# Seven handshake semaphores of the MoE item loop start from a base count of one, with their waits offset to match

A Trainium2 kernel in raw Bass, reviewed for correctness before it was run.

## The reference

~~~python
import jax, jax.numpy as jnp
from jax import lax
import numpy as np
D_MODEL = 1024
BATCH = 1
SEQ = 256
DEPTH = 2
N_MIXERS = 2
N_A = (DEPTH + 1) // 2
N_B = DEPTH // 2
EPS = 1e-6
MLA_HEADS = 16
MLA_Q_LORA = 384
MLA_KV_LORA = 256
MLA_NOPE = 64
MLA_ROPE = 32
MLA_V = 64
MLA_IN = MLA_Q_LORA + MLA_KV_LORA + MLA_ROPE
ROPE_THETA = 10000.0
Q_BLOCK = 128
HG_HEADS = 8
HG_DK = 128
HG_DV = D_MODEL // HG_HEADS
HG_WIDTH = HG_HEADS * HG_DK
HG_VWIDTH = HG_HEADS * HG_DV
HG_IN = 2 * HG_WIDTH + 2 * HG_VWIDTH
HG_CHUNK = 64
D_FF = 3584
N_EXPERTS = 8
TOP_K = 2
D_FF_EXPERT = 3584
kernel_name = 'hybrid_mla_hgrn2_moe'
def rms_norm(x, g):
    xf = x.astype(jnp.float32)
    y = xf * lax.rsqrt(jnp.mean(xf * xf, axis=-1, keepdims=True) + EPS)
    return (y * g.astype(jnp.float32)).astype(x.dtype)
def rope_tables(positions):
    inv_freq = ROPE_THETA ** (-jnp.arange(0, MLA_ROPE, 2, dtype=jnp.float32) / MLA_ROPE)
    ang = positions.astype(jnp.float32)[..., None] * inv_freq
    return jnp.cos(ang), jnp.sin(ang)
def apply_rope(x, cos, sin):
    xf = x.astype(jnp.float32)
    half = MLA_ROPE // 2
    x1, x2 = xf[..., :half], xf[..., half:]
    return jnp.concatenate([x1 * cos - x2 * sin, x2 * cos + x1 * sin], axis=-1).astype(x.dtype)
def causal_latent_attention(qn, qr, kn, kr, v):
    B, S, H, _ = qn.shape
    nb = S // Q_BLOCK
    scale = (MLA_NOPE + MLA_ROPE) ** -0.5
    qn_b = qn.reshape(B, nb, Q_BLOCK, H, MLA_NOPE).transpose(1, 0, 2, 3, 4)
    qr_b = qr.reshape(B, nb, Q_BLOCK, H, MLA_ROPE).transpose(1, 0, 2, 3, 4)
    key_idx = jnp.arange(S)
    def block(args):
        qn_i, qr_i, blk = args
        s = (jnp.einsum('bqhd,bkhd->bhqk', qn_i, kn)
             + jnp.einsum('bqhr,bkr->bhqk', qr_i, kr)).astype(jnp.float32) * scale
        q_idx = blk * Q_BLOCK + jnp.arange(Q_BLOCK)
        mask = key_idx[None, :] <= q_idx[:, None]
        s = jnp.where(mask, s, -jnp.inf)
        p = jax.nn.softmax(s, axis=-1).astype(v.dtype)
        return jnp.einsum('bhqk,bkhd->bqhd', p, v)
    out = lax.map(block, (qn_b, qr_b, jnp.arange(nb)))
    return out.transpose(1, 0, 2, 3, 4).reshape(B, S, H * MLA_V)
def mla_mixer(hn, cos, sin, w_in, q_norm_g, w_q_up, kv_norm_g, w_kv_up, w_o):
    B, S, _ = hn.shape
    proj = hn @ w_in
    c_q = proj[..., :MLA_Q_LORA]
    c_kv = proj[..., MLA_Q_LORA:MLA_Q_LORA + MLA_KV_LORA]
    k_r = proj[..., MLA_Q_LORA + MLA_KV_LORA:]
    q = (rms_norm(c_q, q_norm_g) @ w_q_up).reshape(B, S, MLA_HEADS, MLA_NOPE + MLA_ROPE)
    qn, qr = q[..., :MLA_NOPE], q[..., MLA_NOPE:]
    qr = apply_rope(qr, cos[:, :, None, :], sin[:, :, None, :])
    kr = apply_rope(k_r, cos, sin)
    kv = (rms_norm(c_kv, kv_norm_g) @ w_kv_up).reshape(B, S, MLA_HEADS, MLA_NOPE + MLA_V)
    kn, v = kv[..., :MLA_NOPE], kv[..., MLA_NOPE:]
    o = causal_latent_attention(qn, qr, kn, kr, v)
    return o @ w_o
def hgrn2_chunked(q, k, v, log_f):
    B, S, H, dk = q.shape
    dv = v.shape[-1]
    C = HG_CHUNK
    N = S // C
    to_chunks = lambda a: a.reshape(B, N, C, H, a.shape[-1]).transpose(0, 3, 1, 2, 4)
    q, k, v, log_f = to_chunks(q), to_chunks(k), to_chunks(v), to_chunks(log_f)
    b = jnp.cumsum(log_f, axis=3)
    b_last = b[:, :, :, -1:, :]
    qd = q * jnp.exp(b)
    kd = k * jnp.exp(-b)
    A = jnp.einsum('bhnck,bhnsk->bhncs', qd, kd)
    tril = jnp.tril(jnp.ones((C, C), dtype=bool))
    A = jnp.where(tril, A, 0.0)
    o_intra = jnp.einsum('bhncs,bhnsv->bhncv', A, v)
    kv = jnp.einsum('bhnsk,bhnsv->bhnkv', k * jnp.exp(b_last - b), v)
    decay = jnp.exp(b_last[:, :, :, 0, :])
    def step(state, inp):
        d, kv_n = inp
        return d[..., None] * state + kv_n, state
    _, s_prev = lax.scan(step, jnp.zeros((B, H, dk, dv), jnp.float32),
                         (jnp.moveaxis(decay, 2, 0), jnp.moveaxis(kv, 2, 0)))
    s_prev = jnp.moveaxis(s_prev, 0, 2)
    o = o_intra + jnp.einsum('bhnck,bhnkv->bhncv', qd, s_prev)
    return o.transpose(0, 2, 3, 1, 4).reshape(B, S, H, dv)
def hgrn2_mixer(hn, lb, w_in, out_norm_g, w_o):
    B, S, _ = hn.shape
    proj = hn @ w_in
    q = proj[..., :HG_WIDTH]
    f_pre = proj[..., HG_WIDTH:2 * HG_WIDTH]
    i_in = proj[..., 2 * HG_WIDTH:2 * HG_WIDTH + HG_VWIDTH]
    g = proj[..., 2 * HG_WIDTH + HG_VWIDTH:]
    heads_k = lambda a: a.astype(jnp.float32).reshape(B, S, HG_HEADS, HG_DK)
    heads_v = lambda a: a.astype(jnp.float32).reshape(B, S, HG_HEADS, HG_DV)
    lb = lb.astype(jnp.float32).reshape(HG_HEADS, HG_DK)
    f = lb + (1.0 - lb) * jax.nn.sigmoid(heads_k(f_pre))
    log_f = jnp.log(f)
    k = 1.0 - f
    o = hgrn2_chunked(heads_k(q) * HG_DK ** -0.5, k, heads_v(i_in), log_f)
    o = rms_norm(o, out_norm_g) * jax.nn.silu(heads_v(g))
    return o.reshape(B, S, HG_VWIDTH).astype(hn.dtype) @ w_o
def swiglu(t, w_gate, w_up, w_down):
    return (jax.nn.silu(t @ w_gate) * (t @ w_up)) @ w_down
def moe_ffn(hn, router, w_gate, w_up, w_down):
    B, S, D = hn.shape
    t = hn.reshape(B * S, D)
    logits = (t @ router).astype(jnp.float32)
    vals, idx = lax.top_k(logits, TOP_K)
    w = jax.nn.softmax(vals, axis=-1)
    gate = jnp.sum(jax.nn.one_hot(idx, N_EXPERTS, dtype=jnp.float32) * w[..., None], axis=1)
    gate = gate.astype(t.dtype)
    y = jnp.zeros_like(t)
    for e in range(N_EXPERTS):
        y = y + gate[:, e:e + 1] * swiglu(t, w_gate[e], w_up[e], w_down[e])
    return y.reshape(B, S, D)
def _w(key, shape, fan_in):
    return jax.random.normal(key, shape, jnp.float32) * (fan_in ** -0.5)
def _gain(key, shape):
    return 1.0 + 0.02 * jax.random.normal(key, shape, jnp.float32)
def setup_inputs(seed: int = 0) -> dict:
    key = jax.random.key(seed)
    ks = jax.random.split(key, 26)
    x = jax.random.normal(ks[0], (BATCH, SEQ, D_MODEL), jnp.float32)
    offset = jax.random.randint(ks[1], (BATCH, 1), 0, 1024, dtype=jnp.int32)
    positions = jnp.arange(SEQ, dtype=jnp.int32)[None, :] + offset
    return {
        'x': x,
        'positions': positions,
        'mix_norm': _gain(ks[2], (DEPTH, D_MODEL)),
        'ffn_norm': _gain(ks[3], (DEPTH, D_MODEL)),
        'final_norm': _gain(ks[4], (D_MODEL,)),
        'mla_w_in': _w(ks[5], (N_A, D_MODEL, MLA_IN), D_MODEL),
        'mla_q_norm': _gain(ks[6], (N_A, MLA_Q_LORA)),
        'mla_w_q_up': _w(ks[7], (N_A, MLA_Q_LORA, MLA_HEADS * (MLA_NOPE + MLA_ROPE)), MLA_Q_LORA),
        'mla_kv_norm': _gain(ks[8], (N_A, MLA_KV_LORA)),
        'mla_w_kv_up': _w(ks[9], (N_A, MLA_KV_LORA, MLA_HEADS * (MLA_NOPE + MLA_V)), MLA_KV_LORA),
        'mla_w_o': _w(ks[10], (N_A, MLA_HEADS * MLA_V, D_MODEL), MLA_HEADS * MLA_V),
        'hgrn_w_in': _w(ks[11], (N_B, D_MODEL, HG_IN), D_MODEL),
        'hgrn_lower_bounds': 0.5 * jax.random.normal(ks[12], (DEPTH, HG_WIDTH), jnp.float32),
        'hgrn_out_norm': _gain(ks[13], (N_B, HG_DV)),
        'hgrn_w_o': _w(ks[14], (N_B, HG_VWIDTH, D_MODEL), HG_VWIDTH),
        'ffn_w_gate': _w(ks[15], (N_A, D_MODEL, D_FF), D_MODEL),
        'ffn_w_up': _w(ks[16], (N_A, D_MODEL, D_FF), D_MODEL),
        'ffn_w_down': _w(ks[17], (N_A, D_FF, D_MODEL), D_FF),
        'moe_router': _w(ks[18], (N_B, D_MODEL, N_EXPERTS), D_MODEL),
        'moe_w_gate': _w(ks[19], (N_B, N_EXPERTS, D_MODEL, D_FF_EXPERT), D_MODEL),
        'moe_w_up': _w(ks[20], (N_B, N_EXPERTS, D_MODEL, D_FF_EXPERT), D_MODEL),
        'moe_w_down': _w(ks[21], (N_B, N_EXPERTS, D_FF_EXPERT, D_MODEL), D_FF_EXPERT),
    }
def reference(x, positions, mix_norm, ffn_norm, final_norm,
              mla_w_in, mla_q_norm, mla_w_q_up, mla_kv_norm, mla_w_kv_up, mla_w_o,
              hgrn_w_in, hgrn_lower_bounds, hgrn_out_norm, hgrn_w_o,
              ffn_w_gate, ffn_w_up, ffn_w_down,
              moe_router, moe_w_gate, moe_w_up, moe_w_down):
    cos, sin = rope_tables(positions)
    lb_all = jnp.cumsum(jax.nn.softmax(hgrn_lower_bounds.astype(jnp.float32), axis=0), axis=0)
    lb_all = lb_all - lb_all[0:1]
    h = x
    for i in range(DEPTH):
        j = i // N_MIXERS
        hn = rms_norm(h, mix_norm[i])
        if i % N_MIXERS == 0:
            h = h + mla_mixer(hn, cos, sin, mla_w_in[j], mla_q_norm[j], mla_w_q_up[j],
                              mla_kv_norm[j], mla_w_kv_up[j], mla_w_o[j])
        else:
            h = h + hgrn2_mixer(hn, lb_all[i], hgrn_w_in[j], hgrn_out_norm[j], hgrn_w_o[j])
        hn = rms_norm(h, ffn_norm[i])
        if i % 2 == 0:
            h = h + swiglu(hn, ffn_w_gate[j], ffn_w_up[j], ffn_w_down[j])
        else:
            h = h + moe_ffn(hn, moe_router[j], moe_w_gate[j], moe_w_up[j], moe_w_down[j])
    return rms_norm(h, final_norm)
_drawn_inputs = setup_inputs
def setup_inputs(seed=0):
    import zlib
    import numpy as np
    out = dict(_drawn_inputs(seed))
    spreads = {}
    factors = {}
    for name, (base, spread) in spreads.items():
        noise = np.random.default_rng([zlib.crc32(name.encode()), seed]).standard_normal(out[name].shape)
        drawn = base * np.exp(spread * noise) if base else spread * noise
        out[name] = __import__('jax').numpy.asarray(drawn.astype(out[name].dtype))
    for name, factor in factors.items():
        out[name] = (out[name] * factor).astype(out[name].dtype)
    return out
~~~

## The kernel before

This version passed the check below.

Parts that the change does not touch are left out, as marked.

~~~python
from contextlib import ExitStack
import numpy as np
import concourse.bass as bass
from concourse import mybir
F32 = mybir.dt.float32
F32R = mybir.dt.float32r
I32 = mybir.dt.int32
U32 = mybir.dt.uint32
ALU = mybir.AluOpType
ACT = mybir.ActivationFunctionType
AX = mybir.AxisListType
P = 128
D = 1024
SEQ = 256
TT = SEQ // P
KD = D // P
HALF = 512
EPS = 1e-6
HEADS, NOPE, ROPE, VD = 16, 64, 32, 64
QL, KVL = 384, 256
MLA_IN = QL + KVL + ROPE
QD = NOPE + ROPE
ROPE_THETA = 10000.0
HG, DK, CH = 8, 128, 64
NCH = SEQ // CH
FF = 3584
FB = FF // HALF
E = 8
RAW, SPLIT, CW = 6, 3, 2048
AHEAD = 2
NEG = -1e30
N_IN, N_QUP, N_KVUP, N_O = 3, 3, 2, 4
C_IN = 0
C_QUP = C_IN + N_IN
C_KVUP = C_QUP + N_QUP
C_O = C_KVUP + N_KVUP
C_FFN = C_O + N_O
C_DOWN = C_FFN + 4 * FB
C_HG = C_DOWN + 2 * FB
C_HGO = C_HG + 16
C_MOE = C_HGO + 4
PER_ITEM = 6 * FB
MAX_EXTRA = 3
MAX_ITEMS = E + MAX_EXTRA
# ... lines 45 to 61 left out
def item_chunks():
# ... lines 63 to 69 left out
    return out
def at_most(x, low=0):
    return x if x > low else low
def trunk(nc, w, out):
    ctx = ExitStack()
    def sb(name, shape, dt=F32, where=None):
        return (where or ctx).enter_context(nc.sbuf_tensor(name, shape, dt))
    def sem(name):
        return ctx.enter_context(nc.semaphore(name))
    with ctx:
# ... lines 80 to 91 left out
        bank = [ctx.enter_context(nc.psum_tensor(f"bank{i}", [P, HALF], F32)) for i in range(8)]
# ... lines 93 to 124 left out
        C_END = C_MOE + AHEAD + 1
# ... lines 126 to 756 left out
        with ph:
# ... lines 758 to 781 left out
            NC_ = SEQ // CH
# ... lines 783 to 1009 left out
                                else:
                                    for t in range(TT):
                                        last = mm3(bank[(0 if B < 6 else 4) + 2 * (B % 2) + t][:, :],
                                                   tok(hnT, kt, t), weights(c0 + q, k, 0, HALF, HALF),
                                                   kt == 0, kt == KD - 1)
                            last.then_inc(chunk_used, 1)
                    pe.wait_ge(kdec_ready, 1)
                    pe.wait_ge(vg_copied, 4)
                    for t in range(TT):
                        for g in range(2):
                            for a in range(4):
                                last = nc.tensor.transpose(bank[2 * t + g][:, a * P:(a + 1) * P],
                                                           g3[:, 4 * g + a, t * P:(t + 1) * P], ident[:])
                            last.then_inc(kdT_done, 1)
                    pe.wait_ge(kdT_copied, 6)
                    pe.wait_ge(vg_copied, 8)
                    pe.wait_ge(kd_ready, 1)
                    pe.wait_ge(qd_ready, 1)
                    def head_scores(i):
                        if i >= 2:
                            pe.wait_ge(a_ready, i - 1)
                            pe.wait_ge(state_ready, i - 1)
                        for t in range(TT):
                            last = nc.tensor.matmul(bank[i % 2][:, t * P:(t + 1) * P], g1[:, i, t * P:(t + 1) * P],
                                                    qd[:, i, t * P:(t + 1) * P], start=True, stop=True)
                        last.then_inc(a_done, 1)
                        hd = slice(i * DK, (i + 1) * DK)
                        for n, (kd, t) in enumerate(((kd_even, 0), (kd_odd, 0), (kd_even, 1))):
                            last = nc.tensor.matmul(bank[2 + i % 2][:, n * DK:(n + 1) * DK], kd[:, t, hd], v[:, t, hd],
                                                    start=True, stop=True)
                        last.then_inc(kv_done, 1)
                    head_scores(0)
                    for i in range(HG):
                        if i + 1 < HG:
                            head_scores(i + 1)
                        pe.wait_ge(a_ready, i + 1)
                        pe.wait_ge(state_ready, i + 1)
                        if i >= 2:
                            pe.wait_ge(o_copied, i - 1)
                        hd = slice(i * DK, (i + 1) * DK)
                        for t in range(TT):
                            ob = bank[4 + i % 2][:, t * DK:(t + 1) * DK]
                            nc.tensor.matmul(ob, att[:, i % 2, t * P:(t + 1) * P], v[:, t, hd], start=True, stop=True)
                            for half in range(2):
                                n = 2 * t + half
                                if n == 0:
                                    continue
                                last = nc.tensor.matmul(ob[half * CH:(half + 1) * CH, :],
                                                        qd[:, i, n * CH:(n + 1) * CH], state[:, i % 2, n - 1, :],
                                                        start=False, stop=True, skip_group_check=True)
                        last.then_inc(o_done, 1)
                    transpose_pe(o_sb, on_ready, lambda t: t + 1, nT_done)
                    pe.wait_ge(nT_lo_ready, 16)
                    pe.wait_ge(o_copied, HG)
                    out_proj_pe(C_HGO, 4, hnT)
        ph = ExitStack()
        with ph:
            rt_raw = sb("rt_raw", [P, KD, E], where=ph)
            rt_hi = sb("rt_hi", [P, KD, E], F32R, where=ph)
            rt_lo = sb("rt_lo", [P, KD, E], F32R, where=ph)
            logit = sb("logit", [P, TT, E], where=ph)
            top = sb("top", [P, TT, 8], where=ph)
            topi = sb("topi", [P, TT, 8], U32, where=ph)
            topf = sb("topf", [P, TT, 8], where=ph)
            sel = sb("sel", [P, TT, 2, E], where=ph)
            wts = sb("wts", [P, TT, 4], where=ph)
            gates = sb("gates", [P, TT, E], where=ph)
            chosen = sb("chosen", [P, TT, E], where=ph)
            slot = sb("slot", [P, TT, E], where=ph)
            count = sb("count", [P, E], where=ph)
            over = sb("over", [P, E], where=ph)
            rank = sb("rank", [P, E], where=ph)
            scratch = sb("scratch", [P, E], where=ph)
            iota_e = sb("iota_e", [P, E], where=ph)
            ones_e = sb("ones_e", [P, E], where=ph)
            iota_s = sb("iota_s", [P, P], where=ph)
            before = sb("before", [P, P], where=ph)
            ones = sb("ones", [P, P], where=ph)
            shift = sb("shift", [P, 16], where=ph)
            plan_f = sb("plan_f", [P, 16], where=ph)
            plan = sb("plan", [1, 16], I32, where=ph)
            slot_i = sb("slot_i", [P, TT], where=ph)
            onehot = sb("onehot", [P, TT, P], where=ph)
            onehotT = sb("onehotT", [P, SEQ], F32R, where=ph)
            xT_hi = sb("xT_hi", [P, KD, P], F32R, where=ph)
            xT_lo = sb("xT_lo", [P, KD, P], F32R, where=ph)
            silu2 = sb("silu2", [P, 2, HALF], where=ph)
            hid2 = sb("hid2", [P, 2, HALF], where=ph)
            hT_hi = sb("hT_hi", [P, 2, 4, P], F32R, where=ph)
            hT_lo = sb("hT_lo", [P, 2, 4, P], F32R, where=ph)
            y_hi = sb("y_hi", [P, D], F32R, where=ph)
            y_lo = sb("y_lo", [P, D], F32R, where=ph)
            rt_loaded = sem("rt_loaded")
            moe_const = sem("moe_const")
            rt_hi_ready = sem("rt_hi_ready")
            rt_lo_ready = sem("rt_lo_ready")
            logits_done = sem("logits_done")
            diff_ready = sem("diff_ready")
            e2_ready = sem("e2_ready")
            chosen_ready = sem("chosen_ready")
            places_done = sem("places_done")
            plan_ready = sem("plan_ready")
            slot_ready = sem("slot_ready")
            onehot_ready = sem("onehot_ready")
            gathered = sem("gathered")
            xT_hi_ready = sem("xT_hi_ready")
            xT_lo_ready = sem("xT_lo_ready")
            onehotT_done = sem("onehotT_done")
            onehotT_ready = sem("onehotT_ready")
            silu2_ready = sem("silu2_ready")
            hid2_ready = sem("hid2_ready")
            hT_done = sem("hT_done")
            hT_hi_ready = sem("hT_hi_ready")
            hT_lo_ready = sem("hT_lo_ready")
            y_hi_ready = sem("y_hi_ready")
            y_lo_ready = sem("y_lo_ready")
            scattered = sem("scattered")
            combined = sem("combined")
            out_stored = sem("out_stored")
            G, U_, T_, Y, X = (0, 1), 2, 3, (4, 5), (6, 7)
            TURN = 16 * PER_ITEM // RAW
            def n_items_on(eng):
                eng.wait_ge(plan_ready, 1)
                return eng.value_load(plan[0:1, 12:13], min_val=E, max_val=MAX_ITEMS)
            def expert_on(eng, i):
                return eng.value_load(plan[0:1, bass.ds(i, 1)], min_val=0, max_val=E - 1)
            with nc.Block() as block:
                @block.sync
                def _(sp):
                    def load(k, i, e):
                        c = C_MOE + k
                        sp.wait_ge(lo_ready, PER_ITEM * i + (c - RAW + 1))
                        nc.sync.dma_start(w_raw[:, c % RAW, :].rearrange("p (k n) -> p k n",
                                                                         k=2 if item[k][0] == "down" else 4),
                                          item_dram(k, e)).then_inc(raw_loaded[c % RAW], 16)
                    first = RAW + AHEAD + 1
                    with sp.Fori(0, E - 1) as i:
                        for k in range(first, PER_ITEM):
                            load(k, i, i)
                        for k in range(first):
                            load(k, i + 1, i + 1)
                    for k in range(first, PER_ITEM):
                        load(k, E - 1, E - 1)
                    n = n_items_on(sp)
                    with sp.If(n > E):
                        with sp.Fori(E, n) as i:
                            e = expert_on(sp, i)
                            for k in range(PER_ITEM):
                                load(k, i, e)
                    for k in range(AHEAD + 1):
                        load(k, n, 0)
                    for t in range(TT):
                        sp.wait_ge(hn_ready, 4 * TT + t + 1)
                        nc.sync.dma_start(out[0, t * P:(t + 1) * P, :], hn[:, t, :]).then_inc(out_stored, 16)
                    sp.wait_ge(out_stored, 16 * TT)
                @block.gpsimd
                def _(pool):
                    for tile, value in ((before, 1.0), (ones, 1.0), (ones_e, 1.0), (shift, 0.0), (plan_f, 0.0)):
                        pool_link(nc.gpsimd.memset(tile[:], value))
                    pool_link(nc.gpsimd.memset(shift[:, E:16], float(-P)))
                    pool_link(nc.gpsimd.affine_select(out=before[:], in_=before[:], compare_op=ALU.is_gt, fill=0.0,
                                                      base=0, pattern=[[1, P]], channel_multiplier=-1))
                    pool_link(nc.gpsimd.iota(iota_s[:], pattern=[[1, P]], base=0, channel_multiplier=0,
                                             allow_small_or_imprecise_dtypes=True))
                    nc.gpsimd.iota(iota_e[:], pattern=[[1, E]], base=0, channel_multiplier=0,
                                   allow_small_or_imprecise_dtypes=True).then_inc(moe_const, 1)
                @block.scalar
                def _(act):
                    nc.scalar.dma_start(rt_raw[:], w["moe_router"][0].rearrange("(k p) e -> p k e", p=P)
                                        ).then_inc(rt_loaded, 16)
                    load_gain(4, "final_norm", None)
                    act.wait_ge(h_added, 12)
                    norm_act(3)
                    transpose_act(nT_done, 16, nT_hi_ready)
                    act.wait_ge(rt_loaded, 16)
                    nc.scalar.activation(rt_hi[:], rt_raw[:], ACT.Copy).then_inc(rt_hi_ready, 1)
                    act.wait_ge(diff_ready, 1)
                    nc.scalar.activation(wts[:, :, 0:1], wts[:, :, 0:1], ACT.Exp).then_inc(e2_ready, 1)
                    def xT_act(item_no):
                        for g in range(2):
                            act.wait_ge(gathered, 2 * item_no + (g + 1))
                            nc.scalar.activation(xT_hi[:, 4 * g:4 * g + 4, :], bank4(X[g]), ACT.Copy
                                                 ).then_inc(xT_hi_ready, 1)
                    xT_act(0)
                    n = n_items_on(act)
                    with act.Fori(0, n) as i:
                        base, turn = PER_ITEM * i, TURN * i
                        def silu_of(b):
                            act.wait_ge(chunk_used, base + (C_MOE + (2 if b == 0 else 6 * b)))
                            act.wait_ge(hid2_ready, FB * i + at_most(b - 1))
                            nc.scalar.activation(silu2[:, b % 2, :], bank[G[b % 2]][:, :], ACT.Silu
                                                 ).then_inc(silu2_ready, 1)
                        def hT_of(b):
                            act.wait_ge(hT_done, FB * i + (b + 1))
                            if b >= 2:
                                act.wait_ge(chunk_used, base + (C_MOE + 6 * (b - 1) + 4))
                            else:
                                act.wait_ge(chunk_used, base + C_MOE)
                            nc.scalar.activation(hT_hi[:, b % 2, :, :], bank4(T_), ACT.Copy).then_inc(hT_hi_ready, 1)
                        for k in range(AHEAD + 1, PER_ITEM + AHEAD + 1):
                            split_hi(C_MOE + k, base, turn)
                            if k % 6 == 1 and k > 1 and k < PER_ITEM - 1:
                                silu_of(k // 6)
                                hT_of(k // 6 - 1)
                            elif k == 3:
                                silu_of(0)
                            elif k == 9:
                                act.wait_ge(onehotT_done, i + 1)
                                act.wait_ge(scattered, 4 * i)
                                nc.scalar.activation(onehotT[:], bank[T_][:, 0:SEQ], ACT.Copy
                                                     ).then_inc(onehotT_ready, 1)
                            elif k == PER_ITEM - 2:
                                hT_of(FB - 1)
                            elif k == PER_ITEM - 1:
                                xT_act(i + 1)
                            elif k == PER_ITEM + 1:
                                for g in range(2):
                                    act.wait_ge(chunk_used, base + (C_MOE + PER_ITEM))
                                    nc.scalar.activation(y_hi[:, g * HALF:(g + 1) * HALF], bank[Y[g]][:, :], ACT.Copy
                                                         ).then_inc(y_hi_ready, 1)
                    act.wait_ge(combined, 4 * n)
                    norm_act(4)
                @block.vector
                def _(dve):
                    norm_dve(3)
                    transpose_dve(16, nT_hi_ready, nT_lo_ready)
                    dve.wait_ge(rt_hi_ready, 1)
                    nc.vector.tensor_tensor(rt_lo[:], rt_raw[:], rt_hi[:].bitcast(F32), ALU.subtract
                                            ).then_inc(rt_lo_ready, 1)
                    dve.wait_ge(moe_const, 1)
                    dve.wait_ge(logits_done, 1)
                    dve_link(nc.vector.tensor_copy(logit[:], bank[4][:, 0:TT * E].rearrange(
                        "p (t e) -> p t e", t=TT)))
                    for t in range(TT):
                        dve_link(nc.vector.max(top[:, t, :], logit[:, t, :]))
                        dve_link(nc.vector.max_index(topi[:, t, :], top[:, t, :], logit[:, t, :]))
                    nc.vector.tensor_tensor(wts[:, :, 0:1], top[:, :, 1:2], top[:, :, 0:1], ALU.subtract
                                            ).then_inc(diff_ready, 1)
                    dve_link(nc.vector.tensor_copy(topf[:], topi[:]))
                    for t in range(TT):
                        for a in range(2):
                            last = nc.vector.tensor_scalar(sel[:, t, a, :], iota_e[:], topf[:, t, a:a + 1], None,
                                                           ALU.is_equal)
                    dve_link(last)
                    nc.vector.tensor_tensor(chosen[:], sel[:, :, 0, :], sel[:, :, 1, :], ALU.add
                                            ).then_inc(chosen_ready, 1)
                    dve.wait_ge(e2_ready, 1)
                    dve_link(nc.vector.tensor_scalar(wts[:, :, 1:2], wts[:, :, 0:1], 1.0, None, ALU.add))
                    dve_link(nc.vector.reciprocal(wts[:, :, 2:3], wts[:, :, 1:2]))
                    dve_link(nc.vector.tensor_tensor(wts[:, :, 3:4], wts[:, :, 2:3], wts[:, :, 0:1], ALU.mult))
                    for t in range(TT):
                        dve_link(nc.vector.tensor_scalar(gates[:, t, :], sel[:, t, 0, :], wts[:, t, 2:3], None,
                                                         ALU.mult))
                        dve_link(nc.vector.scalar_tensor_tensor(gates[:, t, :], sel[:, t, 1, :], wts[:, t, 3:4],
                                                                gates[:, t, :], ALU.mult, ALU.add))
                    dve.wait_ge(places_done, 1)
                    dve_link(nc.vector.tensor_scalar(slot[:], bank[5][:, 0:TT * E].rearrange(
                        "p (t e) -> p t e", t=TT), 1.0, None, ALU.add))
                    dve_link(nc.vector.tensor_tensor(slot[:], slot[:], chosen[:], ALU.mult))
                    dve_link(nc.vector.tensor_scalar(slot[:], slot[:], -1.0, None, ALU.add))
                    dve_link(nc.vector.tensor_scalar(over[:], bank[5][:, TT * E:(TT + 1) * E], float(P), None,
                                                     ALU.is_gt))
                    dve_link(nc.vector.tensor_tensor_scan(rank[:], ones_e[:], over[:], 0.0, ALU.mult, ALU.add))
                    dve_link(nc.vector.tensor_scalar(plan_f[:, 12:13], rank[:, E - 1:E], float(E), None, ALU.add))
                    dve_link(nc.vector.tensor_tensor(rank[:], rank[:], over[:], ALU.mult))
                    dve_link(nc.vector.tensor_copy(plan_f[:, 0:E], iota_e[:]))
                    for r in range(MAX_EXTRA):
                        dve_link(nc.vector.tensor_scalar(scratch[:], rank[:], float(r + 1), None, ALU.is_equal))
                        dve_link(nc.vector.tensor_tensor(scratch[:], scratch[:], iota_e[:], ALU.mult))
                        dve_link(nc.vector.tensor_reduce(plan_f[:, E + r:E + r + 1], scratch[:], AX.X, ALU.add))
                    nc.vector.tensor_copy(plan[:], plan_f[0:1, :]).then_inc(plan_ready, 1)
                    def onehot_of(item_no, e):
                        nc.vector.tensor_scalar(slot_i[:], slot[:, :, bass.ds(e, 1)].rearrange("p t e -> p (t e)"),
                                                shift[:, bass.ds(item_no, 1)], None, ALU.add
                                                ).then_inc(slot_ready, 1)
                        dve.wait_ge(slot_ready, item_no + 1)
                        nc.vector.tensor_scalar(onehot[:, 0, :], iota_s[:], slot_i[:, 0:1], None, ALU.is_equal)
                        nc.vector.tensor_scalar(onehot[:, 1, :], iota_s[:], slot_i[:, 1:2], None, ALU.is_equal
                                                ).then_inc(onehot_ready, 1)
                    def xT_dve(item_no):
                        for g in range(2):
                            dve.wait_ge(xT_hi_ready, 2 * item_no + (g + 1))
                            nc.vector.tensor_tensor(xT_lo[:, 4 * g:4 * g + 4, :], bank4(X[g]),
                                                    xT_hi[:, 4 * g:4 * g + 4, :].bitcast(F32), ALU.subtract
                                                    ).then_inc(xT_lo_ready, 1)
                    n = n_items_on(dve)
                    onehot_of(0, 0)
                    xT_dve(0)
                    with dve.Fori(0, n) as i:
                        base = PER_ITEM * i
                        def hid_of(b):
                            dve.wait_ge(silu2_ready, FB * i + (b + 1))
                            dve.wait_ge(chunk_used, base + (C_MOE + (4 if b == 0 else 6 * b + 2)))
                            dve.wait_ge(hT_done, FB * i + at_most(b - 1))
                            nc.vector.tensor_tensor(hid2[:, b % 2, :], silu2[:, b % 2, :], bank[U_][:, :], ALU.mult
                                                    ).then_inc(hid2_ready, 1)
                        def hT_of(b):
                            dve.wait_ge(hT_hi_ready, FB * i + (b + 1))
                            nc.vector.tensor_tensor(hT_lo[:, b % 2, :, :], bank4(T_),
                                                    hT_hi[:, b % 2, :, :].bitcast(F32), ALU.subtract
                                                    ).then_inc(hT_lo_ready, 1)
                        for k in range(AHEAD + 1, PER_ITEM + AHEAD + 1):
                            split_lo(C_MOE + k, base)
                            if k % 6 == 3 and k > 3 and k < PER_ITEM - 1:
                                hid_of(k // 6)
                            elif k == 5:
                                hid_of(0)
                            elif k % 6 == 1 and k > 1 and k < PER_ITEM - 1:
                                hT_of(k // 6 - 1)
                            elif k == 26:
                                dve.wait_ge(onehotT_done, i + 1)
                                dve.wait_ge(gathered, 2 * i + 2)
                                onehot_of(i + 1, expert_on(dve, i + 1))
                            elif k == PER_ITEM - 2:
                                hT_of(FB - 1)
                            elif k == PER_ITEM - 1:
                                xT_dve(i + 1)
                            elif k == PER_ITEM + 1:
                                for g in range(2):
                                    dve.wait_ge(y_hi_ready, 2 * i + (g + 1))
                                    part = slice(g * HALF, (g + 1) * HALF)
                                    nc.vector.tensor_tensor(y_lo[:, part], bank[Y[g]][:, :], y_hi[:, part].bitcast(F32),
                                                            ALU.subtract).then_inc(y_lo_ready, 1)
                                e = expert_on(dve, i)
                                dve.wait_ge(combined, 4 * i)
                                for g in range(2):
                                    for t in range(TT):
                                        dve.wait_ge(scattered, 4 * i + (2 * g + t + 1))
                                        part = h[:, t, g * HALF:(g + 1) * HALF]
                                        nc.vector.scalar_tensor_tensor(
                                            part, bank[X[t]][:, :], gates[:, t, bass.ds(e, 1)], part,
                                            ALU.mult, ALU.add).then_inc(combined, 1)
                    norm_dve(4)
                @block.tensor
                def _(pe):
                    transpose_pe(hn, hn_ready, lambda t: 3 * TT + t + 1, nT_done)
                    pe.wait_ge(nT_lo_ready, 20)
                    pe.wait_ge(rt_lo_ready, 1)
                    for t in range(TT):
                        for k in range(KD):
                            last = mm3(bank[4][:, t * E:(t + 1) * E], tok(hnT, k, t),
                                       (rt_hi[:, k, :], rt_lo[:, k, :]), k == 0, k == KD - 1)
                    last.then_inc(logits_done, 1)
                    pe.wait_ge(chosen_ready, 1)
                    nc.tensor.matmul(bank[5][:, 0:E], before[:], chosen[:, 0, :], start=True, stop=True)
                    nc.tensor.matmul(bank[5][:, E:2 * E], ones[:], chosen[:, 0, :], start=True, stop=False)
                    nc.tensor.matmul(bank[5][:, E:2 * E], before[:], chosen[:, 1, :], start=False, stop=True)
                    for t in range(TT):
                        last = nc.tensor.matmul(bank[5][:, 2 * E:3 * E], ones[:], chosen[:, t, :],
                                                start=t == 0, stop=t == TT - 1)
                    last.then_inc(places_done, 1)
                    n = n_items_on(pe)
                    def gather(item_no):
                        pe.wait_ge(onehot_ready, item_no + 1)
                        for g in range(2):
                            for j in range(4):
                                for t in range(TT):
                                    col = (4 * g + j) * P
                                    last = nc.tensor.matmul(bank[X[g]][:, j * P:(j + 1) * P], hn[:, t, col:col + P],
                                                            onehot[:, t, :], start=t == 0, stop=t == TT - 1)
                            last.then_inc(gathered, 1)
                    gather(0)
                    with pe.Fori(0, n) as i:
                        base = PER_ITEM * i
                        def project(k, b0):
                            for q in range(2):
                                c = C_MOE + k + q
                                chunk_here(c, base)
                                if k == 0:
                                    pe.wait_ge(xT_lo_ready, 2 * i + (q + 1))
                                for j in range(4):
                                    kt = 4 * q + j
                                    last = mm3(bank[b0][:, :], (xT_hi[:, kt, :], xT_lo[:, kt, :]),
                                               weights(c, j, 0, HALF, HALF), kt == 0, kt == KD - 1)
                                last.then_inc(chunk_used, 1)
                        def transposes(b):
                            pe.wait_ge(hid2_ready, FB * i + (b + 1))
                            pe.wait_ge(hT_lo_ready, FB * i + b)
                            if b == 1:
                                pe.wait_ge(onehotT_ready, i + 1)
                            for j in range(4):
                                last = nc.tensor.transpose(bank[T_][:, j * P:(j + 1) * P],
                                                           hid2[:, b % 2, j * P:(j + 1) * P], ident[:])
                            last.then_inc(hT_done, 1)
                        def down(k, b, q):
                            c = C_MOE + k
                            chunk_here(c, base)
                            pe.wait_ge(hT_lo_ready, FB * i + (b + 1))
                            for j in range(2):
                                kt = 2 * q + j
                                a = (hT_hi[:, b % 2, kt, :], hT_lo[:, b % 2, kt, :])
                                for g in range(2):
                                    last = mm3(bank[Y[g]][:, :], a, weights(c, j, g * HALF, (g + 1) * HALF, D),
                                               b == 0 and kt == 0, b == FB - 1 and kt == 3)
                            last.then_inc(chunk_used, 1)
                        for b in range(FB):
                            k0 = 0 if b == 0 else 6 * b - 2
                            pe.wait_ge(silu2_ready, FB * i + at_most(b - 1))
                            project(k0, G[b % 2])
                            if b:
                                transposes(b - 1)
                            pe.wait_ge(hid2_ready, FB * i + b)
                            project(k0 + 2, U_)
                            if b == 1:
                                pe.wait_ge(hT_lo_ready, FB * i + 1)
                                for t in range(TT):
                                    last = nc.tensor.transpose(bank[T_][:, t * P:(t + 1) * P], onehot[:, t, :], ident[:])
                                last.then_inc(onehotT_done, 1)
                                pe.wait_ge(y_lo_ready, 2 * i)
                            if b:
                                down(k0 + 4, b - 1, 0)
                                if b == FB - 1:
                                    transposes(b)
                                down(k0 + 5, b - 1, 1)
                        pe.wait_ge(combined, 4 * i)
                        gather(i + 1)
                        down(PER_ITEM - 2, FB - 1, 0)
                        down(PER_ITEM - 1, FB - 1, 1)
                        for g in range(2):
                            pe.wait_ge(y_lo_ready, 2 * i + (g + 1))
                            for t in range(TT):
                                if g == 0:
                                    pe.wait_ge(xT_lo_ready, 2 * i + 4)
                                else:
                                    pe.wait_ge(combined, 4 * i + (t + 1))
                                part = slice(g * HALF, (g + 1) * HALF)
                                a = onehotT[:, t * P:(t + 1) * P]
                                nc.tensor.matmul(bank[X[t]][:, :], a, y_hi[:, part], start=True, stop=False)
                                nc.tensor.matmul(bank[X[t]][:, :], a, y_lo[:, part], start=False, stop=True
                                                 ).then_inc(scattered, 1)
_INS = ["x", "positions", "mix_norm", "ffn_norm", "final_norm", "mla_w_in", "mla_q_norm", "mla_w_q_up",
        "mla_kv_norm", "mla_w_kv_up", "mla_w_o", "hgrn_w_in", "hgrn_lower_bounds", "hgrn_out_norm",
        "hgrn_w_o", "ffn_w_gate", "ffn_w_up", "ffn_w_down", "moe_router", "moe_w_gate", "moe_w_up",
        "moe_w_down"]
def kernel(**inputs):
    import concourse.bacc as bacc
    from concourse.bass_utils import run_bass_kernel_spmd
    nc = bacc.Bacc("TRN2", target_bir_lowering=False, num_devices=1)
    arrays, w = {}, {}
    for name in _INS:
        a = np.ascontiguousarray(inputs[name])
        arrays[f"in_{name}"] = a
        w[name] = nc.dram_tensor(f"in_{name}", a.shape, mybir.dt.from_np(a.dtype), kind="ExternalInput").ap()
    out = nc.dram_tensor("out", (1, SEQ, D), F32, kind="ExternalOutput").ap()
    trunk(nc, w, out)
    r = run_bass_kernel_spmd(nc, [arrays], core_ids=[0])
    return r.results[0]["out"]
~~~

## The change

The change gives seven semaphores of the expert loop an initial count of `PRIMED = 1`, added once by the engine that later increments them. Every wait on those semaphores gets `+ PRIMED`, so first-trip waits that used to ask for zero now ask for a real increment. The data flow, buffers, banks and instruction order of the loop stay as they were.

~~~diff
--- before.py
+++ after.py
@@ -1126,8 +1126,9 @@
             scattered = sem("scattered")
             combined = sem("combined")
             out_stored = sem("out_stored")
             G, U_, T_, Y, X = (0, 1), 2, 3, (4, 5), (6, 7)
+            PRIMED = 1
             TURN = 16 * PER_ITEM // RAW
             def n_items_on(eng):
                 eng.wait_ge(plan_ready, 1)
                 return eng.value_load(plan[0:1, 12:13], min_val=E, max_val=MAX_ITEMS)
@@ -1189,19 +1190,20 @@
                         for g in range(2):
                             act.wait_ge(gathered, 2 * item_no + (g + 1))
                             nc.scalar.activation(xT_hi[:, 4 * g:4 * g + 4, :], bank4(X[g]), ACT.Copy
                                                  ).then_inc(xT_hi_ready, 1)
+                    act.sem_inc(silu2_ready, PRIMED)
                     xT_act(0)
                     n = n_items_on(act)
                     with act.Fori(0, n) as i:
                         base, turn = PER_ITEM * i, TURN * i
                         def silu_of(b):
                             act.wait_ge(chunk_used, base + (C_MOE + (2 if b == 0 else 6 * b)))
-                            act.wait_ge(hid2_ready, FB * i + at_most(b - 1))
+                            act.wait_ge(hid2_ready, FB * i + at_most(b - 1) + PRIMED)
                             nc.scalar.activation(silu2[:, b % 2, :], bank[G[b % 2]][:, :], ACT.Silu
                                                  ).then_inc(silu2_ready, 1)
                         def hT_of(b):
-                            act.wait_ge(hT_done, FB * i + (b + 1))
+                            act.wait_ge(hT_done, FB * i + (b + 1) + PRIMED)
                             if b >= 2:
                                 act.wait_ge(chunk_used, base + (C_MOE + 6 * (b - 1) + 4))
                             else:
                                 act.wait_ge(chunk_used, base + C_MOE)
@@ -1214,9 +1216,9 @@
                             elif k == 3:
                                 silu_of(0)
                             elif k == 9:
                                 act.wait_ge(onehotT_done, i + 1)
-                                act.wait_ge(scattered, 4 * i)
+                                act.wait_ge(scattered, 4 * i + PRIMED)
                                 nc.scalar.activation(onehotT[:], bank[T_][:, 0:SEQ], ACT.Copy
                                                      ).then_inc(onehotT_ready, 1)
                             elif k == PER_ITEM - 2:
                                 hT_of(FB - 1)
@@ -1226,9 +1228,9 @@
                                 for g in range(2):
                                     act.wait_ge(chunk_used, base + (C_MOE + PER_ITEM))
                                     nc.scalar.activation(y_hi[:, g * HALF:(g + 1) * HALF], bank[Y[g]][:, :], ACT.Copy
                                                          ).then_inc(y_hi_ready, 1)
-                    act.wait_ge(combined, 4 * n)
+                    act.wait_ge(combined, 4 * n + PRIMED)
                     norm_act(4)
                 @block.vector
                 def _(dve):
                     norm_dve(3)
@@ -1292,16 +1294,18 @@
                             nc.vector.tensor_tensor(xT_lo[:, 4 * g:4 * g + 4, :], bank4(X[g]),
                                                     xT_hi[:, 4 * g:4 * g + 4, :].bitcast(F32), ALU.subtract
                                                     ).then_inc(xT_lo_ready, 1)
                     n = n_items_on(dve)
+                    for primed in (hid2_ready, hT_lo_ready, y_lo_ready, combined):
+                        dve.sem_inc(primed, PRIMED)
                     onehot_of(0, 0)
                     xT_dve(0)
                     with dve.Fori(0, n) as i:
                         base = PER_ITEM * i
                         def hid_of(b):
-                            dve.wait_ge(silu2_ready, FB * i + (b + 1))
+                            dve.wait_ge(silu2_ready, FB * i + (b + 1) + PRIMED)
                             dve.wait_ge(chunk_used, base + (C_MOE + (4 if b == 0 else 6 * b + 2)))
-                            dve.wait_ge(hT_done, FB * i + at_most(b - 1))
+                            dve.wait_ge(hT_done, FB * i + at_most(b - 1) + PRIMED)
                             nc.vector.tensor_tensor(hid2[:, b % 2, :], silu2[:, b % 2, :], bank[U_][:, :], ALU.mult
                                                     ).then_inc(hid2_ready, 1)
                         def hT_of(b):
                             dve.wait_ge(hT_hi_ready, FB * i + (b + 1))
@@ -1330,12 +1334,12 @@
                                     part = slice(g * HALF, (g + 1) * HALF)
                                     nc.vector.tensor_tensor(y_lo[:, part], bank[Y[g]][:, :], y_hi[:, part].bitcast(F32),
                                                             ALU.subtract).then_inc(y_lo_ready, 1)
                                 e = expert_on(dve, i)
-                                dve.wait_ge(combined, 4 * i)
+                                dve.wait_ge(combined, 4 * i + PRIMED)
                                 for g in range(2):
                                     for t in range(TT):
-                                        dve.wait_ge(scattered, 4 * i + (2 * g + t + 1))
+                                        dve.wait_ge(scattered, 4 * i + (2 * g + t + 1) + PRIMED)
                                         part = h[:, t, g * HALF:(g + 1) * HALF]
                                         nc.vector.scalar_tensor_tensor(
                                             part, bank[X[t]][:, :], gates[:, t, bass.ds(e, 1)], part,
                                             ALU.mult, ALU.add).then_inc(combined, 1)
@@ -1367,8 +1371,10 @@
                                     col = (4 * g + j) * P
                                     last = nc.tensor.matmul(bank[X[g]][:, j * P:(j + 1) * P], hn[:, t, col:col + P],
                                                             onehot[:, t, :], start=t == 0, stop=t == TT - 1)
                             last.then_inc(gathered, 1)
+                    for primed in (hT_done, scattered):
+                        pe.sem_inc(primed, PRIMED)
                     gather(0)
                     with pe.Fori(0, n) as i:
                         base = PER_ITEM * i
                         def project(k, b0):
@@ -1382,10 +1388,10 @@
                                     last = mm3(bank[b0][:, :], (xT_hi[:, kt, :], xT_lo[:, kt, :]),
                                                weights(c, j, 0, HALF, HALF), kt == 0, kt == KD - 1)
                                 last.then_inc(chunk_used, 1)
                         def transposes(b):
-                            pe.wait_ge(hid2_ready, FB * i + (b + 1))
-                            pe.wait_ge(hT_lo_ready, FB * i + b)
+                            pe.wait_ge(hid2_ready, FB * i + (b + 1) + PRIMED)
+                            pe.wait_ge(hT_lo_ready, FB * i + b + PRIMED)
                             if b == 1:
                                 pe.wait_ge(onehotT_ready, i + 1)
                             for j in range(4):
                                 last = nc.tensor.transpose(bank[T_][:, j * P:(j + 1) * P],
@@ -1393,9 +1399,9 @@
                             last.then_inc(hT_done, 1)
                         def down(k, b, q):
                             c = C_MOE + k
                             chunk_here(c, base)
-                            pe.wait_ge(hT_lo_ready, FB * i + (b + 1))
+                            pe.wait_ge(hT_lo_ready, FB * i + (b + 1) + PRIMED)
                             for j in range(2):
                                 kt = 2 * q + j
                                 a = (hT_hi[:, b % 2, kt, :], hT_lo[:, b % 2, kt, :])
                                 for g in range(2):
@@ -1403,36 +1409,36 @@
                                                b == 0 and kt == 0, b == FB - 1 and kt == 3)
                             last.then_inc(chunk_used, 1)
                         for b in range(FB):
                             k0 = 0 if b == 0 else 6 * b - 2
-                            pe.wait_ge(silu2_ready, FB * i + at_most(b - 1))
+                            pe.wait_ge(silu2_ready, FB * i + at_most(b - 1) + PRIMED)
                             project(k0, G[b % 2])
                             if b:
                                 transposes(b - 1)
-                            pe.wait_ge(hid2_ready, FB * i + b)
+                            pe.wait_ge(hid2_ready, FB * i + b + PRIMED)
                             project(k0 + 2, U_)
                             if b == 1:
-                                pe.wait_ge(hT_lo_ready, FB * i + 1)
+                                pe.wait_ge(hT_lo_ready, FB * i + 1 + PRIMED)
                                 for t in range(TT):
                                     last = nc.tensor.transpose(bank[T_][:, t * P:(t + 1) * P], onehot[:, t, :], ident[:])
                                 last.then_inc(onehotT_done, 1)
-                                pe.wait_ge(y_lo_ready, 2 * i)
+                                pe.wait_ge(y_lo_ready, 2 * i + PRIMED)
                             if b:
                                 down(k0 + 4, b - 1, 0)
                                 if b == FB - 1:
                                     transposes(b)
                                 down(k0 + 5, b - 1, 1)
-                        pe.wait_ge(combined, 4 * i)
+                        pe.wait_ge(combined, 4 * i + PRIMED)
                         gather(i + 1)
                         down(PER_ITEM - 2, FB - 1, 0)
                         down(PER_ITEM - 1, FB - 1, 1)
                         for g in range(2):
-                            pe.wait_ge(y_lo_ready, 2 * i + (g + 1))
+                            pe.wait_ge(y_lo_ready, 2 * i + (g + 1) + PRIMED)
                             for t in range(TT):
                                 if g == 0:
                                     pe.wait_ge(xT_lo_ready, 2 * i + 4)
                                 else:
-                                    pe.wait_ge(combined, 4 * i + (t + 1))
+                                    pe.wait_ge(combined, 4 * i + (t + 1) + PRIMED)
                                 part = slice(g * HALF, (g + 1) * HALF)
                                 a = onehotT[:, t * P:(t + 1) * P]
                                 nc.tensor.matmul(bank[X[t]][:, :], a, y_hi[:, part], start=True, stop=False)
                                 nc.tensor.matmul(bank[X[t]][:, :], a, y_lo[:, part], start=False, stop=True
~~~

## The check

The check is the build for the chip, then a run in the instruction-level simulator with its race detector on. The run must end, and the outputs must be finite and agree with the reference within bounds. The ways it can end:

A. it passes
B. a data race: two accesses to the same memory (SBUF, PSUM or DRAM) that nothing orders, a PSUM bank conflict among them
C. a semaphore race: a wait that different increments can meet, or an increment or clear that is not ordered with a wait and can change what the wait sees
D. deadlock or hang: instructions wait on each other for ever, whether the build finds the cycle, the simulator stops, or the run times out
E. NaN or inf turns up in an output or on the way
F. wrong values: finite, but they differ from the reference by more than the check allows
G. a read of memory that was never written or still holds another tile's data, or an access out of bounds
H. the build refuses the kernel: no space, an operand or instruction that the hardware rules do not allow, or a check of the builder such as low-precision accumulation
I. the chip stops the program with an error

## The review, before the run

**Complete pairing of primes and waits.** This is the main risk. A missed wait would pass one increment early, and a missed prime would hang. Taking each semaphore in turn:

- `silu2_ready`: primed by ACT and incremented only by ACT in `silu_of`. Waits are DVE `hid_of` and the PE wait at the head of the `b` loop. Both are shifted.
- `hid2_ready`: primed and incremented by DVE. Waits are ACT `silu_of`, PE `transposes`, and PE before `project(k0 + 2, U_)`. All three are shifted.
- `hT_lo_ready`: primed and incremented by DVE. Waits are PE `transposes`, `down`, and the `b == 1` branch. All three are shifted.
- `y_lo_ready`: primed and incremented by DVE. The PE waits `2 * i` and `2 * i + (g + 1)` are both shifted.
- `combined`: primed and incremented by DVE. The waits are DVE `4 * i`, PE `4 * i`, PE `4 * i + (t + 1)`, and ACT `4 * n` after the loop. All four are shifted.
- `hT_done`: primed and incremented by PE. Waits are ACT `hT_of` and DVE `hid_of`. Both are shifted.
- `scattered`: primed and incremented by PE. Waits are ACT at `k == 9` and the DVE combine. Both are shifted.

SP and GpSimd wait on none of the seven. `hT_hi_ready`, `xT_hi_ready`, `xT_lo_ready`, `y_hi_ready`, `onehotT_done`, `onehotT_ready`, `gathered` and `chunk_used` are neither primed nor shifted, so they stay consistent. All seven semaphores are created in this phase, so earlier phases do not increment them.

**Once only.** Each `sem_inc` stands before its engine's `Fori`, so it runs once. With n = 8, `combined` ends at 1 + 32 and ACT waits for 33. With n = 11 it is 45 against 45. `hid2_ready` ends at 1 + 7n, and the last PE wait, `transposes(6)` at i = n - 1, asks for 7(n - 1) + 7 + 1 = 7n + 1.

**Order of increments on one semaphore.** The Trainium skill's PSUM page warns that an increment on a sequencer instruction does not show that earlier engine work has finished. Here the prime is the first increment in its engine's program. The later `then_inc` increments come from instructions issued after it on the same engine. The first count is therefore always the prime, and count v + 1 is always the v-th real completion. No second engine increments any of the seven.

**What a prime-only wait orders.** It orders nothing about data made in the loop, and the old wait for zero ordered nothing either. PE at i = 0, b = 2 asks `silu2_ready` for 1 + 1, which is the prime plus the first Silu, so `G[0]` is still protected. DVE at b = 2 asks `hT_done` for 2, which is the first transpose group, so `hid2[:, 0, :]` is still free. PE's `combined >= 4 * i + 1 + PRIMED` before refilling `X[0]` in the g = 1 scatter still needs the first combine of that item.

**Startup deadlock.** ACT primes after the Exp and before `xT_act(0)`. DVE primes after `plan_ready` and before `onehot_of(0, 0)`. PE primes after `plan_ready` and before `gather(0)`. None of the seven is needed before those points. PE reaches its first primed wait after `gather(0)`, which needs only `onehot_ready`. ACT first waits on `hid2_ready` inside its loop, after DVE's primes. No new cycle appears.

**Buffers, banks, numerics.** There is no change of tile, slice, bank or matmul flag. The extra constant only alters the offset in wait values already built from `i` or `n`.

**Least trusted place.** The seven standalone `sem_inc` calls deserve the least trust. They mix a sequencer increment with engine increments on one semaphore, and the shown code has no earlier use of that call. A strict detector or the builder could object. Same-engine program order answers the ordering concern.

Chances: A 83%, B 2%, C 7%, D 3%, E 0.5%, F 1%, G 0.5%, H 2.5%, I 0.5%.

Forecast: A

## The result

The version passed the check.

## Which parts matter

Each of these was run through the same check:

- the change without its part at lines 1296 to 1337 (from `onehot_of(0, 0)`) of the kernel before: deadlocked ("DeadlockException: Deadlock detected! / simulate(): machine quiescent with 7 timeline(s) still parked — deadlock: /   core 0 I-5096: parked on SemWait { wait: SyncWait { sync_type: semaphore, id: 207, ant_name: Some("hid2_ready"), wait_mode: sem_ge_reg, wait_value: None, wait_reg: Some("Activation_tmp_5093") }, receive_overhead_ns: 8 }")
- the change without its part at lines 1371 to 1397 (from `gather(0)`) of the kernel before: deadlocked ("DeadlockException: Deadlock detected! / simulate(): machine quiescent with 10 timeline(s) still parked — deadlock: /   core 0 I-5126: parked on SemWait { wait: SyncWait { sync_type: semaphore, id: 208, ant_name: Some("hT_done"), wait_mode: sem_ge_reg, wait_value: None, wait_reg: Some("Activation_tmp_5122") }, receive_overhead_ns: 4 }")
- the change without its part at lines 1407 to 1418 (from `pe.wait_ge(silu2_ready, FB * i + at_most(b - 1))`) of the kernel before: failed with a data race ("PsumBankConflict: PSUM bank conflict (core 0): PE WRITE(bank3) and the earlier Activation READ(bank3) both use PSUM bank 3, partitions 0-31, and nothing orders them: the earlier instruction is Activation instruction #304 and engine PE is only synchronized with Activation instructions through #302. Two engines may not access one 2048-byte PSUM bank within the same 32-partition quadrant at the same time, reads included and whether or not their bytes overlap (here partitions 0-127 on Activation and 0-127 on PE): the bank is one single-ported RAM per partiti")

## Why

The change holds because each shifted count has both halves: one prime before the loop on the engine that owns the semaphore, and `+ PRIMED` on every wait. The three runs each remove part of that pairing, and each fails. The first two ranges mix primes and waits, and the third holds four waits, so the numbers below show which removed line explains each failure.

**`hid2_ready`, prime on DVE.** The first run drops `dve.sem_inc(primed, PRIMED)` for four semaphores and the DVE wait offsets.
- PE order at i = 0, b = 0: `project(0, G[0])`, then `pe.wait_ge(hid2_ready, FB * i + b + PRIMED)` asking for 1, then `project(2, U_)`.
- DVE order: `hid_of(0)` comes at `k == 5`, waits for `chunk_used` at C_MOE + 4, then makes the first `hid2_ready` increment.
- ACT order: `silu_of(0)` comes at `k == 3` and also asks `hid2_ready` for 1.

PE waits for DVE's product. That product waits for the chunks PE uses only after its wait. ACT waits for the same product, which fits the printed park on `hid2_ready` from an Activation register. In the passing version the prime supplies that 1.

**`hT_done`, prime on PE.** The second run drops the PE primes of `hT_done` and `scattered`, and the offsets in `transposes` and `down`.
- PE order on the first trip: `transposes(0)` brings `hT_done` to 1. The `b == 1` branch then asks `hT_lo_ready` for 2. `transposes(1)`, the next `hT_done` increment, follows in b = 2.
- ACT order: at `k == 7`, `hT_of(0)` asks `hT_done` for 0 + 1 + 1 = 2, then increments `hT_hi_ready`.
- DVE order: its `hT_of(0)` waits for `hT_hi_ready`, then increments `hT_lo_ready`.

ACT waits for `transposes(1)`, DVE waits for ACT, and PE waits for DVE before it reaches `transposes(1)`. The printed park on `hT_done` fits. By count, the unshifted wait in `transposes(0)` would also be met by DVE's prime of `hid2_ready` alone. The run reported only the deadlock.

**Bank 3, `T_`.** The third run drops the offsets at the head of the `b` loop, before `project(k0 + 2, U_)` and in the `b == 1` branch. The passing line is `pe.wait_ge(hT_lo_ready, FB * i + 1 + PRIMED)`. At i = 0 it asks for 2: the prime plus DVE's real subtraction for b = 0, which follows ACT's copy of the same bank. Without the offset the prime alone meets it. PE may then write the `onehot` transposes into `bank[T_]` while ACT's `hT_of` reads it. The report names PE WRITE(bank3) against Activation READ(bank3). The loop's other PE writes to that bank, in `transposes`, kept their shifted waits in that run. The message does not name the trip.

**Steady counts.** `silu2_ready`, `hid2_ready`, `hT_lo_ready` and `hT_done` gain 7 per item. `y_lo_ready` gains 2; `combined` and `scattered` gain 4. A prime added once before `Fori` is therefore a fixed offset. ACT's last wait, `4 * n + PRIMED`, equals the final `combined` count.

**Not settled.** These are not run:
- dropping ACT's prime or ACT's offsets;
- dropping the later PE offsets on `combined` and `y_lo_ready`;
- dropping a single wait within a range, such as `y_lo_ready` at `2 * i`;
- moving a `sem_inc` to another place or another engine.

How `split_hi`, `split_lo` and `chunk_here` wait is in lines left out, so the second trace assumes that chunks 4 to 7 become available in order.

## On a chip

No run on a chip is shown. The Trainium skill's PSUM page says that an increment on a sequencer instruction is no sign that earlier engine work has finished; the primes claim no such completion, so by the code this should not matter. How a standalone `sem_inc` is timed on the chip beside `then_inc` increments on the same semaphore is covered by nothing shown.

## The review in hindsight

The forecast was right, and the step that decided it was the table of semaphores: who primes, who increments, and every wait with its offset. Its opening rule, "A missed wait would pass one increment early, and a missed prime would hang", matches the three runs: the deadlocks come where primes are missing, and the bank conflict where PE waits lost their offset.

One thin place remains. The `hT_lo_ready` wait of the `b == 1` branch got only a mention in a list ("the `b == 1` branch"), while the worked buffer checks went to `G[0]`, `hid2[:, 0, :]` and `X[0]`. The third run's bank 3 conflict traces to that branch. Counting 2 against a prime of 1 there would have shown that the offset is what keeps PE's `onehot` transposes off the bank ACT is reading.

The doubt placed on the standalone `sem_inc` calls did not materialise in the simulator. Same-engine program order was a sound answer to it.

## What to carry to other kernels

When a semaphore's base count changes, list every increment and every wait on all engines and compare them with real numbers on the first trip. In the runs here, leaving out primes together with some offsets ended in a deadlock, and leaving out wait offsets alone left a PE write to a PSUM bank unordered with an ACT read of it. Give the most care to waits that guard a bank reused for a second purpose, such as the `onehot` transposes in `T_`: the Trainium skill's PSUM page says the hardware does not arbitrate such a collision.
